# A change to a kernel

A Trainium2 kernel in Tile. Each change is traced through the code before it is run; then its result is given, and at the end why.

## The inputs

From the reference program:

~~~python
D_MODEL = 1024
BATCH = 1
SEQ = 1024
DEPTH = 1
MIX_WIDTH = D_MODEL
GDN_WIDTH = MIX_WIDTH // 2
GDN_HEAD_DIM = 64
GDN_HEADS = GDN_WIDTH // GDN_HEAD_DIM
GDN_CHUNK = 64
CONV_K = 5
SGU_WIDTH = MIX_WIDTH - GDN_WIDTH
SGU_GROUPS = 4
SGU_GROUP_DIM = SGU_WIDTH // SGU_GROUPS
SGU_CHUNK = 128
FF_DIM = 4 * D_MODEL
EPS = 1e-6
SPLIT_SIZES = (GDN_WIDTH, GDN_WIDTH, GDN_WIDTH, GDN_WIDTH,
               GDN_HEADS, GDN_HEADS, GDN_HEADS, GDN_HEADS,
               SGU_WIDTH, SGU_WIDTH)
SPLIT_POINTS = tuple(int(s) for s in np.cumsum(SPLIT_SIZES)[:-1])
IN_COLS = sum(SPLIT_SIZES)
kernel_name = "hybrid_gdn_sgu_encoder_block"
_first_inputs = setup_inputs
_narrow_inputs = setup_inputs
~~~

The reference program's inputs, by name, type and shape:

~~~text
x: float32 [1, 1024, 1024]
norm_mix: float32 [1, 1024]
w_in: float32 [1, 1024, 3104]
conv_w: float32 [1, 5, 1536]
a_log_fwd: float32 [1, 8]
dt_bias_fwd: float32 [1, 8]
a_log_bwd: float32 [1, 8]
dt_bias_bwd: float32 [1, 8]
gdn_norm: float32 [1, 64]
sgu_v_norm: float32 [1, 4, 128]
sgu_w: float32 [1, 4, 128, 128]
sgu_b: float32 [1, 4, 128]
sgu_out_norm: float32 [1, 4, 128]
w_out: float32 [1, 1024, 1024]
norm_ffn: float32 [1, 1024]
w_ff1: float32 [1, 1024, 4096]
w_ff2: float32 [1, 4096, 1024]
norm_final: float32 [1024]
~~~

## The kernel

This version passes the check below. Parts that the changes do not touch are left out, as marked.

~~~python
import math
from contextlib import ExitStack
import numpy as np
import concourse.bass as bass
import concourse.tile as tile
from concourse import mybir
from concourse._compat import with_exitstack
F32 = mybir.dt.float32
F32R = mybir.dt.float32r
I32 = mybir.dt.int32
AF = mybir.ActivationFunctionType
ALU = mybir.AluOpType
AX = mybir.AxisListType
PSUM = bass.MemoryType.PSUM
DRAM = bass.MemoryType.DRAM
P = 128
S = 1024
D = 1024
NT = D // P
NB = S // P
NH = 8
DH = 64
# ... lines 23 to 29 stand in the diff
    def head(self):
        while self.q:
            gen, at = self.q[0]
            if self.cost is None:
                self.ready = max(self.ready, at)
                self.cost = next(gen, None)
            while callable(self.cost) and self.cost():
                self.cost = next(gen, None)
            if self.cost is not None:
                break
            self.q.pop(0)
        return self.cost
class Kern:
    AHEAD = 4.0
    def __init__(self, tc, ctx, a, out):
# ... lines 45 to 51 stand in the diff
        w, end = cost.split(), ready
        for e, c in zip(w[::2], w[1::2]):
            if e == "lat":
                end = ready = ready + float(c)
                continue
            self.t[e] = max(self.t[e], ready) + float(c)
            end = max(end, self.t[e] + 0.2)
            if chain or e == "pe":
                ready = self.t[e] + 0.2
        return end
    def step(self, lane, chain=True):
        self.end = lane.ready = self.tick(lane.cost, lane.ready, chain)
        gen = lane.q[0][0]
        lane.cost = next(gen, None)
# ... lines 66 to 72 left out
    def run(self, *main, until=lambda: False):
        m = Lane()
        m.q = [(g, 0.0) for g in main]
        while not until():
            if main and m.head() is None:
                return
            lanes = [l for l in self.lanes.values() if isinstance(l.head(), str)]
            go = next((l for l in lanes if self.start(l) <= self.t["pe"]), None)
            if go is None and isinstance(m.cost, str):
                m.ready = self.t["pe"]
                self.step(m, False)
                continue
            if go is None:
                if not lanes:
                    assert not main and not any(l.q for l in self.lanes.values())
                    return
                go = min(lanes, key=self.start)
                self.t["pe"] = max(self.t["pe"], self.start(go))
            self.step(go)
    def idle(self, *lanes):
# ... lines 93 to 101 stand in the diff
        nc.gpsimd.tensor_tensor(out, in_, self.mhalf.broadcast_to(list(out.shape)), ALU.pow)
    def mm3(self, ps, lh, ll, rh, rl, start, stop):
        mm = self.nc.tensor.matmul
# ... lines 105 to 129 stand in the diff
        self.convw = sm[:, 8:68].rearrange("p (c t) -> p c t", t=5)
        self.sgub = sm[:, 68:72]
        self.nffn = sm[:, 72:80]
        self.ogain = sm[:, 80:84]
        self.gdng = sm[:, 84:85]
        self.mhalf = cp.tile([P, 1], F32, name="mhalf")
        nc.vector.memset(self.mhalf, -0.5)
        gr = cp.tile([P, 2, 16], F32, name="gater")
        nc.sync.dma_start(gr, a["gatep"].partition_broadcast(P))
        self.alog, self.dtb = gr[:, 0], gr[:, 1]
        self.cg = cp.tile([P, 2, NPAIR, NB, 2], F32, name="cg")
        self.eg = cp.tile([P, 2, NPAIR, NB, 2], F32, name="eg")
        self.kd = cp.tile([P, 2, NPAIR, NB, 2], F32, name="kd")
# ... lines 143 to 157 stand in the diff
        tb = slice(b * P, (b + 1) * P)
        for dt in dts:
# ... lines 160 to 216 stand in the diff
                f(*args)
        w = load(*items[0])
        for it, (kind, p, j) in enumerate(items):
            nxt = None
            if kind == "q":
                n = p * 3 + j - 2
                yield lambda: n < 0 or n in self.taps
                for h in range(2):
                    yield "pe 5.2 dve .6" + (" act 1 pool 2.3" if h else "")
                    if h == 0:
                        x = self.cvp.tile([P, S + 4], F32, tag="cx", name="cx", bufs=2)
                        nc.gpsimd.memset(x[:, 0:2], 0.0)
                        nc.gpsimd.memset(x[:, S + 2:S + 4], 0.0)
                    else:
                        nxt = load(*items[it + 1])
                    ps = self.psd()
                    th = slice(h * 512, h * 512 + 512)
                    for dt in range(NT):
                        self.mm3(ps, w[:, 0, dt], w[:, 1, dt], self.xh[dt][:, th], self.xl[dt][:, th],
                                 dt == 0, dt == NT - 1)
                    late.append((self.evac_qkv, ps, x, h, p, j))
# ... lines 238 to 254 stand in the diff
    def evac_qkv(self, ps, x, h, p, j):
        self.nc.vector.tensor_tensor(x[:, 2 + h * 512:514 + h * 512], ps, self.rrow[:, h * 512:h * 512 + 512],
                                     ALU.mult)
        if h == 1:
            self.side(f"conv{(p * 3 + j) % 2}", self.conv(p, j, x))
    def evac_sgu(self, ps, uv, i, g, h):
        b = h * 4 + i
# ... lines 262 to 281 stand in the diff
        nc.vector.tensor_tensor(s2, s, s, ALU.mult)
        nc.vector.tensor_scalar(e, s2, 1.0 / 17, 1.0 / 15, ALU.mult, ALU.add)
        nc.vector.tensor_tensor(e, e, s2, ALU.mult)
        for k in (13, 11, 9, 7, 5, 3):
            nc.vector.scalar_tensor_tensor(e, e, 1.0 / k, s2, ALU.add, ALU.mult)
# ... lines 287 to 329 stand in the diff
        acc = self.cvp.tile([P, S], F32, tag="ca", name="ca", bufs=2)
        cw = self.convw[:, p * 3 + j]
        nc.scalar.activation(acc, x[:, 0:S], AF.Copy, scale=cw[:, 0:1])
        for t in range(1, 5):
            yield "dve 1.2"
            nc.vector.scalar_tensor_tensor(acc, x[:, t:t + S], cw[:, t:t + 1], acc, ALU.mult, ALU.add)
        self.taps.add(p * 3 + j)
        yield "act 1.6"
        nc.scalar.activation(acc, acc, AF.Silu)
        if j < 2:
            n = self.cvp.tile([P, 2, 16], F32, tag="nrm", name="nrm", bufs=2)
# ... lines 341 to 347 stand in the diff
            tv = tok[:, h * 4:h * 4 + 4].rearrange("p b c -> p (b c)")
            nc.scalar.copy(tv, pt)
            if j < 2:
                nc.scalar.activation(pt, tv, AF.Square)
                nc.vector.tensor_reduce(n[:, 0, h * 8:h * 8 + 8], pt.rearrange("p (k d) -> p k d", d=DH), AX.X, ALU.add)
        if j < 2:
            yield "pool 3.3"
            self.rsqrt(n[:, 1], n[:, 0], mul=DH ** -0.5 if j == 0 else 1.0)
            yield "dve 1.1"
            tv = tok.rearrange("p b (t d) -> p (b t) d", d=DH)
            nc.vector.tensor_tensor(tv, tv, n[:, 1].unsqueeze(2).broadcast_to([P, 16, DH]), ALU.mult)
        nc.sync.dma_start(self.tok_d[p, j], tok.rearrange("p b c -> p (b c)"))
        for h in range(2 if j < 2 else 0):
            if h == 0:
# ... lines 362 to 368 stand in the diff
            nc.scalar.copy(self.cm[:, j, h * 512:h * 512 + 512], pt)
        self.ready[p] += 1
# ... lines 371 to 399 stand in the diff
            for w in (0, 1):
                yield "pe 1.4 dve 1.2"
                ps = self.psg()
                for b in range(NB):
                    for c in range(2):
                        ch = slice(b * P + c * 64, b * P + c * 64 + 64)
                        kq = cm[hh * 64:hh * 64 + 64]
                        nc.tensor.matmul(ps[c * 64:c * 64 + 64, b * 64:b * 64 + 64], kq[:, 1, ch], kq[:, w, ch],
                                         start=True, stop=True)
                pv = ps.rearrange("p (b i) -> p b i", i=64)
                for r in range(2):
                    dst = (n5 if w else A5)[:, r, :, hh]
                    nc.vector.tensor_tensor(dst, pv, n5[:, 0, :, hh] if r == w == 0 else dst, ALU.mult)
        self.gram += 1
        nc.sync.dma_start(self.a_d[p], A.rearrange("p u i -> p (u i)"))
        X = tkp.tile([P, 32, 32], F32, tag="lane", name="lane")
        for q in range(4):
            yield "dve 1.2"
# ... lines 418 to 423 stand in the diff
        nc.vector.tensor_copy(bu, self.beta[:, :, p].rearrange("p r b t -> p r (b t)"))
        nc.vector.transpose(bl, bu.rearrange("p r u -> p (r u)"))
        nc.vector.scalar_tensor_tensor(X, X, -1.0, bl.unsqueeze(1).broadcast_to([P, 32, 32]), ALU.mult, ALU.mult)
# ... lines 427 to 433 stand in the diff
            nc.vector.tensor_tensor(X[:, k + 1:32, 0:k], X[:, k + 1:32, 0:k], tv, ALU.add)
        yield "dve 2.6"
        nc.vector.memset(X.rearrange("p c r -> p (c r)")[:, 0:1024:33], 1.0)
        nc.vector.tensor_tensor(X, X, bl.unsqueeze(2).broadcast_to([P, 32, 32]), ALU.mult)
        V = tkp.tile([P, U, 32], F32, tag="V", name="V")
        VT = tkp.tile([P, U, 32], F32, tag="VT", name="VT")
        nc.vector.transpose(V.rearrange("p u c -> p c u"), X)
        yield "dve 1.2"
        nc.vector.transpose(VT.rearrange("p u r -> p r u"), X.rearrange("p c r -> p r c"))
        yt = tkp.tile([P, U, 32], F32, tag="lane", name="yt")
        for g in range(2):
            yield "pe 1.2 act 1"
            py = self.psg()
# ... lines 447 to 453 stand in the diff
                               py[q * 32:q * 32 + 32])
        yield "pe 2 act 2"
        T = self.tbd
        ph = self.psg()
        for q in (1, 3):
            qs = slice(q * 32, q * 32 + 32)
            q0 = slice(q * 32 - 32, q * 32)
            for u in range(16):
                nc.tensor.matmul(ph[q0, u * 32:u * 32 + 32], yt[qs, u], V[qs, u], start=True, stop=True)
                nc.tensor.matmul(ph[qs, u * 32:u * 32 + 32], V[qs, 16 + u], yt[qs, 16 + u], start=True, stop=True)
            for s_, r, o in ((q0, 0, 32), (qs, 1, 0)):
                nc.scalar.mul(T[s_, r * 16:r * 16 + 16, o:o + 32], ph[s_].rearrange("p (u j) -> p u j", j=32), -1.0)
        for q in range(4):
            yield "act 1.1"
            qs = slice(q * 32, q * 32 + 32)
            o = 32 * (q % 2)
# ... lines 470 to 483 stand in the diff
        u, v = uv[:, :, 0:P], uv[:, :, P:2 * P]
        n4 = [P, 4, P]
        def scaled(x):
            yield "act .5 dve .6"
            sq = self.psg().rearrange("p (b c) -> p b c", c=P)
            nc.scalar.activation(sq, x, AF.Square)
            n = sp.tile([P, 2, 4], F32, tag="sn", name="sn", bufs=2)
            nc.vector.tensor_reduce(n[:, 0], sq, AX.X, ALU.add)
            yield "pool 1.2"
            self.rsqrt(n[:, 1], n[:, 0], 1.0 / P)
            nc.gpsimd.tensor_tensor(x, x, n[:, 1].unsqueeze(2).broadcast_to(n4), ALU.mult)
# ... lines 495 to 511 left out
    def groups(self, p):
        for i, b in enumerate((0, 7, 1, 6, 2, 5, 3, 4)):
            self.side(f"g{(p * NB + i) % 3}", self.group(p, b))
    def state(self, p):
        if p not in self.st:
            sp = self.scanp
            self.st[p] = dict(MT=sp.tile([P, NB, 2, P], F32, tag="MT", name="MT"),
                              Pst=sp.tile([P, NB, 2, 2, DH], F32, tag="Pst", name="Pst"),
                              QT=sp.tile([P, NB, 2, P], F32, tag="QT", name="QT"),
                              oacc=sp.tile([P, NB, P], F32, tag="oacc", name="oacc"), done=set())
        return self.st[p]
    def group(self, p, b):
        nc, gp = self.nc, self.groupp
        yield lambda: p < 2 or p - 2 in self.normed
        yield "lat 4"
        st = self.state(p)
        Tr, Ar, Kr = (x[self.gi % len(x)] for x in self.ring)
        self.gi += 1
        qk = gp.tile([P, 2, 2, DH], F32, tag="qk", name="qk", bufs=3)
        vke = gp.tile([P, 2, 3, DH], F32, tag="vke", name="vke", bufs=3)
        tv = self.tok_d[p].rearrange("j p (b c) -> p j b c", c=P)
        nc.sync.dma_start(qk.rearrange("p j t d -> p j (t d)"), tv[:, 0:2, b])
        nc.sync.dma_start(vke[:, :, 0], tv[:, 2, b].rearrange("p (t d) -> p t d", d=DH))
        for src, dst in ((self.t_d, Tr), (self.a_d, Ar)):
            td = src[p].rearrange("p (r b t i) -> p r b t i", r=2, b=NB, t=2)
            for c in range(2):
                h = slice(c * 64, c * 64 + 64)
# ... lines 539 to 564 left out
        for l, ps in ((Kr, pp), (Ar, pa)):
# ... lines 566 to 589 left out
    def scan(self, p):
        nc = self.nc
        NC = 2 * NB
        ready = lambda b: lambda: p in self.st and {b, NB - 1 - b} <= self.st[p]["done"]
        yield ready(0)
        yield "dve .4"
        sp, st = self.scanp, self.st[p]
        s = sp.tile([P, NC, 2, DH], F32, tag="S", name="S", bufs=1)
# ... lines 598 to 630 left out
    def norm(self, p, oa):
        nc, sp = self.nc, self.scanp
        yield "act .5 dve .6 act .5 dve .6"
        z = sp.tile([P, NB, P], F32, tag="zp", name="zp", bufs=1)
# ... lines 635 to 641 left out
        self.rsqrt(n[:, 1], n[:, 0], 1.0 / DH)
        yield "dve 2.2"
        ok = oa.rearrange("p b (t d) -> p (b t) d", d=DH)
        nc.vector.tensor_tensor(ok, ok, n[:, 1].unsqueeze(2).broadcast_to([P, 16, DH]), ALU.mult)
        nc.vector.tensor_tensor(oa, oa, z, ALU.mult)
        yield from self.to_cm(oa, self.gdng, "A", p)
        self.normed.add(p)
    def to_cm(self, t, gain, *key):
        nc = self.nc
        yield lambda: self.mixes > 0
        for h in range(2):
# ... lines 653 to 659 stand in the diff
                nc.tensor.transpose(pt[:, i * P:i * P + P], t[:, h * 4 + i], self.ident)
            nc.scalar.activation(m[:, 0, hs], pt, AF.Copy, scale=gain)
            nc.vector.scalar_tensor_tensor(m[:, 1, hs], pt, gain, m[:, 0, hs].bitcast(F32), ALU.mult, ALU.subtract)
        self.done.add(key)
    def mix_b(self, g, after=()):
# ... lines 665 to 680 stand in the diff
        for it, (keys, h) in enumerate(todo):
            hs = slice(h * 512, h * 512 + 512)
            yield lambda: all(k in self.done for k in keys)
            mix = [self.mix[k] for k in keys]
            for b in range(NB):
                yield "pe 1.28 dve .6" + (" act 1 dve 1.2" if b == 3 else "")
                if b == 3 and it + 1 < len(todo):
                    nxt = load(*todo[it + 1])
                tb = slice(b * P, (b + 1) * P)
                ps = self.psd()
# ... lines 691 to 697 left out
    def phase3(self):
        nc, a, x1 = self.nc, self.a, self.x1
        with ExitStack() as ctx:
            xp = self.pool("xf", 1, ctx, reuse_waits="tile")
            wp = self.pool("wf", 1, ctx, reuse_waits="tile")
            ps = self.pool("ps3", 1, ctx, space=PSUM)
            ps1 = lambda: ps.tile([P, 512], F32, tag="f1", name="psf1", bufs=4)
            ps2 = lambda: ps.tile([P, 512], F32, tag="f2", name="psf2", bufs=4)
            ss = xp.tile([P, 2, NB], F32, name="ss2")
# ... lines 707 to 714 left out
            xh = [xp.tile([P, S], F32R, name=f"fh{dt}") for dt in range(NT)]
            xl = [xp.tile([P, S], F32R, name=f"fl{dt}") for dt in range(NT)]
            for h in range(2):
                hs = slice(h * 512, h * 512 + 512)
                for dt in range(NT):
                    pt = ps1()
                    for i in range(4):
                        nc.tensor.transpose(pt[:, i * P:i * P + P], x1[h * 4 + i][:, dt * P:(dt + 1) * P], self.ident)
                    g = self.nffn[:, dt:dt + 1]
                    nc.scalar.activation(xh[dt][:, hs], pt, AF.Copy, scale=g)
                    nc.vector.scalar_tensor_tensor(xl[dt][:, hs], pt, g, xh[dt][:, hs].bitcast(F32), ALU.mult,
                                                   ALU.subtract)
            CH = 4
            for c in range(NF // CH):
# ... lines 729 to 735 stand in the diff
                        pf = ps1()
                        for dt in range(NT):
                            ds = slice(dt * P, (dt + 1) * P)
                            self.mm3(pf, w[:, 0, ds], w[:, 1, ds], xh[dt][:, hs], xl[dt][:, hs], dt == 0, dt == NT - 1)
                        r = wp.tile([P, 512], F32, tag="relu", name="relu", bufs=2)
                        nc.scalar.activation(r, pf, AF.Relu)
                        nc.vector.tensor_tensor(r, r, r, ALU.mult)
                        nc.scalar.copy(f[:, 0, hs], r)
                        nc.vector.tensor_tensor(f[:, 1, hs], r, f[:, 0, hs].bitcast(F32), ALU.subtract)
# ... lines 745 to 751 stand in the diff
                        for i in range(CH):
                            self.mm3(pf, ff[i][:, 0, tb], ff[i][:, 1, tb], w2[i][:, 0], w2[i][:, 1], i == 0, i == CH - 1)
                        nc.vector.scalar_tensor_tensor(x1[b][:, ns], pf, r4[:, b:b + 1], x1[b][:, ns], ALU.mult,
                                                       ALU.add)
            nf = wp.tile([P, D], F32, tag="nf", name="nf", bufs=1)
            nc.sync.dma_start(nf, a["nfin"].partition_broadcast(P))
            fs = xp.tile([P, 2, NB], F32, name="fs")
            for b in range(NB):
                nc.scalar.activation(scr(), x1[b], AF.Square, accum_out=fs[:, 0, b:b + 1])
                self.rsqrt(fs[:, 1, b:b + 1], fs[:, 0, b:b + 1], 1.0 / D)
                nc.vector.scalar_tensor_tensor(x1[b], x1[b], fs[:, 1, b:b + 1], nf, ALU.mult, ALU.mult)
                nc.sync.dma_start(self.out[b], x1[b])
    def scratch(self):
        dp = self.pool("scratch", 1, space=DRAM)
        self.z_d = dp.tile([NB, P, 512], F32, name="z_d")
        self.rs_d = dp.tile([S], F32, name="rs_d")
        self.row_d = dp.tile([2, 3, 64, 64], F32, name="row_d")
        self.tok_d = dp.tile([NPAIR, 3, P, NB * P], F32, name="tok_d")
        self.a_d = dp.tile([NPAIR, P, 32 * 64], F32, name="a_d")
        self.t_d = dp.tile([NPAIR, P, 32 * 64], F32, name="t_d")
        self.sg_d = dp.tile([NB, P, 4, P], F32, name="sg_d")
    def build(self):
# ... lines 774 to 800 stand in the diff
        self.st, self.mix, self.mixes, self.done, self.normed = {}, {}, 0, set(), set()
        self.groupp = gp = self.pool("groupp", 2, right, **R)
        self.scanp = self.pool("scanp", 2, right, **R)
        self.ring, self.gi = [], 0
        for nm, k in (("Tr", 3), ("Ar", 3), ("Kr", 3)):
            self.ring.append([gp.tile([P, 2, 2, P], F32, name=f"{nm}{i}", bufs=1) for i in range(k)])
        for i in range(3):
            for x in self.ring:
                nc.gpsimd.memset(x[i], 0.0)
# ... lines 810 to 825 stand in the diff
        right.close()
        left.close()
        pctx.close()
        self.phase3()
# ... lines 830 to 832 left out
def constants():
    i = np.arange(P)
    same = (i[:, None] // 64) == (i[None, :] // 64)
    f = np.float32
    j, k = i[:, None] % 64, np.arange(64)[None, :]
    pre = (same & (i[:, None] <= i[None, :])).astype(f)
# ... lines 839 to 857 stand in the diff
    r["ws"] = c(np.stack([dtile(np.concatenate([su[:, g * P:(g + 1) * P], sv[:, g * P:(g + 1) * P]], 1), 2)
                          for g in range(4)]))
    cw = A["conv_w"][0].reshape(5, 3, NPAIR, P).transpose(3, 2, 1, 0).reshape(P, 60)
    og = A["sgu_out_norm"][0].T
    r["small"] = c(np.concatenate([
        A["norm_mix"][0].reshape(NT, P).T, cw, A["sgu_b"][0].T, A["norm_ffn"][0].reshape(NT, P).T, og,
        np.tile(A["gdn_norm"][0], 2)[:, None]], 1))
    r["gatep"] = c(np.stack([np.concatenate([A["a_log_fwd"][0], A["a_log_bwd"][0]]),
                             np.concatenate([A["dt_bias_fwd"][0], A["dt_bias_bwd"][0]])]))
    r["sgug"] = c(A["sgu_v_norm"][0].reshape(-1))
    r["sguw"] = c(A["sgu_w"][0].transpose(2, 0, 1))
# ... lines 869 to 886 left out
~~~

## The check

Each version is built for the chip and then run in the instruction-level simulator with its race detector on. The run must end, and the outputs must be finite and agree with the reference within bounds. A version can fail by a data race, a semaphore race, a deadlock, NaN or inf, wrong values, a read of memory that it has not written, or a refusal by the build. The simulator fills memory that was never written with NaN and refuses most reads of bytes that still belong to an earlier tile. Tile gives a tile its slot at its first write; tiles of one tag take their slots in the order in which the code first writes them, while other ready work may be reordered; a deadlock over slots is found when the kernel is built. The race detector takes semaphore waits and drains, with what follows from them, as order. Queue order serves between TensorE's matmuls and transposes, except in the row-tile case below; on another engine it does not order a compute instruction's write after an earlier compute instruction's read, whatever the distance. It also counts as data races, when nothing orders them, two engines on one PSUM bank and 32-partition quadrant, reads included; two matmuls from different row tiles of one tiling mode into one bank and quadrant; and two Pool instructions in which different Q7 cores both read or both write the same 16 partitions, the cores being counted from each operand's start partition. A wait on an engine's compute instruction covers its earlier compute instructions. Most reads of SBUF or PSUM bytes last written under another tensor's name are refused, padding included.

## Change 1, to the kernel above

~~~diff
--- before.py
+++ after.py
@@ -23,7 +23,6 @@
 NPAIR = NH // 2
 NF = 32
 EPS = 1e-6
-DBG = {}
 class Lane:
     def __init__(self):
         self.q, self.cost, self.ready = [], None, 0.0
@@ -45,7 +44,7 @@
         self.tc, self.nc, self.ctx, self.a, self.out = tc, tc.nc, ctx, a, out
         self.t = dict(pe=0.0, dve=0.0, act=0.0, pool=0.0)
         self.end = 0.0
-        self.lanes = {k: Lane() for k in ("scan", "norm", "chunk", "conv0", "conv1", "g0", "g1", "g2", "sgu", "mix")}
+        self.lanes = {k: Lane() for k in ("scan", "norm", "gate", "chunk", "prep", "conv0", "conv1", "g0", "g1", "g2", "sgu", "mix")}
     def side(self, lane, *gens):
         self.lanes[lane].q += [(g, self.end) for g in gens]
     def tick(self, cost, ready, chain=True):
@@ -93,9 +92,6 @@
         return lambda: not any(self.lanes[k].head() for k in lanes)
     def pool(self, name, bufs=1, ctx=None, **kw):
         return (ctx or self.ctx).enter_context(self.tc.tile_pool(name=name, bufs=bufs, **kw))
-    def dbg(self, name, ap):
-        if name in DBG:
-            self.nc.sync.dma_start(DBG[name], ap)
     def rsqrt(self, out, in_, scale=1.0, mul=1.0):
         nc = self.nc
         nc.gpsimd.tensor_scalar(in_, in_, scale / mul ** 2, EPS / mul ** 2, ALU.mult, ALU.add)
@@ -105,25 +101,24 @@
         mm(ps, lh, rh, start=start, stop=False)
         mm(ps, lh, rl, start=False, stop=False)
         mm(ps, ll, rh, start=False, stop=stop)
-    def load_w(self, src, shape, raw_pool, w_pool, tag="w"):
+    def load_w(self, src, raw, w, lo):
         nc = self.nc
-        raw = raw_pool.tile([P] + shape, F32, tag="raw", name="raw", bufs=2)
         nc.sync.dma_start(raw, src)
-        w = w_pool.tile([P, 2] + shape, F32R, tag=tag, name="w", bufs={"w": 3, "wo": 4, "w1": 2, "w2": 5, "sguw": 1}[tag])
         nc.scalar.copy(w[:, 0], raw)
-        lo = nc.gpsimd if tag in ("w", "sguw") else nc.vector
         lo.tensor_tensor(w[:, 1], raw, w[:, 0].bitcast(F32), ALU.subtract)
         return w
+    def load_in(self, src, shape):
+        raw = self.rawp.tile([P] + shape, F32, tag="raw", name="raw")
+        w = self.wp.tile([P, 2] + shape, F32R, tag="w", name="w")
+        return self.load_w(src, raw, w, self.nc.gpsimd)
     def consts(self):
         nc, a = self.nc, self.a
         cp = self.cp = self.pool("const")
-        c = cp.tile([P, 128 * 5 + 64 * 3], F32, name="cst")
+        c = cp.tile([P, 128 + 64 * 3], F32, name="cst")
         nc.sync.dma_start(c, a["cst"])
         self.ident = c[:, 0:128]
-        self.tri = [c[:, 128:256], c[:, 256:384]]
-        self.half = [c[:, 384:512], c[:, 512:640]]
-        self.mask_a = c[:, 640:768].rearrange("p (r i) -> p r i", i=64)
-        self.i64 = c[:, 768:832]
+        self.mask_a = c[:, 128:256].rearrange("p (r i) -> p r i", i=64)
+        self.i64 = c[:, 256:320]
         sm = cp.tile([P, 8 + 60 + 4 + 8 + 4 + 1], F32, name="smallc")
         nc.sync.dma_start(sm, a["small"])
         self.nmix = sm[:, 0:8]
@@ -143,15 +138,18 @@
         self.gl = cp.tile([P, NPAIR, NB, 2, 2], F32, name="gl")
         self.beta = cp.tile([P, 2, NPAIR, NB, 2], F32, name="beta")
         self.rstd = cp.tile([P, NB], F32, name="rstd")
-    def load_x(self, dt, xp, rawp):
+    def load_x(self, dt, xp):
         nc = self.nc
-        raw = rawp.tile([P, S], F32, tag="raw", name="xraw")
-        nc.sync.dma_start(raw, self.a["xT"][dt])
+        raw = self.rawp.tile([P, S], F32, tag="raw", name="xraw")
         h = xp.tile([P, S], F32R, name=f"xh{dt}")
         l = xp.tile([P, S], F32R, name=f"xl{dt}")
         g = self.nmix[:, dt:dt + 1]
-        nc.scalar.activation(h, raw, AF.Copy, scale=g)
-        nc.vector.scalar_tensor_tensor(l, raw, g, h.bitcast(F32), ALU.mult, ALU.subtract)
+        k = 2 if dt == 0 else 1
+        for i in range(k):
+            s = slice(i * S // k, (i + 1) * S // k)
+            nc.sync.dma_start(raw[:, s], self.a["xT"][dt][:, s])
+            nc.scalar.activation(h[:, s], raw[:, s], AF.Copy, scale=g)
+            nc.vector.scalar_tensor_tensor(l[:, s], raw[:, s], g, h[:, s].bitcast(F32), ALU.mult, ALU.subtract)
         self.xh.append(h)
         self.xl.append(l)
     def tok_mm(self, ps, b, w, dts):
@@ -160,57 +158,54 @@
             wd = w[dt // 4]
             self.mm3(ps, self.xh[dt][:, tb], self.xl[dt][:, tb], wd[:, 0, dt % 4], wd[:, 1, dt % 4],
                      dt == 0, dt == NT - 1)
-    def z_gates(self, xp, gp, zp):
-        nc, a, rawp, wp = self.nc, self.a, self.rawp, self.wp
-        gt = zp.tile([P, NB, 32], F32, name="gt")
+    def first(self, xp):
+        nc, a = self.nc, self.a
+        N = 288
+        tmp = self.tkp.tile([P, 1024], F32, tag="V", name="tmp")
+        sml = self.tkp.tile([P, 1024], F32, tag="VT", name="sml")
+        ss = sml[:, 0:NB]
         acc = [self.psd() for _ in range(3)] + [self.psg() for _ in range(5)]
-        w1 = []
-        for dt in range(NT):
-            if dt % 4 == 0:
-                w1.append(self.load_w(a["wz"][1, dt // 4], [4, 272], rawp, wp))
-            self.load_x(dt, xp, rawp)
-            for b in range(NB):
-                self.tok_mm(acc[b][:, :272], b, w1, [dt])
-        w0 = [self.load_w(a["wz"][0, h], [4, 272], rawp, wp) for h in range(2)]
-        zraw = zp.tile([P, 2, NB, 272], F32, name="zraw")
-        for b in range(NB):
-            (nc.vector.tensor_copy if b % 2 else nc.scalar.copy)(zraw[:, 1, b], acc[b][:, :272])
-        ss = zp.tile([P, NB], F32, name="ss")
-        for b in range(NB):
-            xr = rawp.tile([P, D], F32, tag="raw", name="xtok")
+        w = []
+        def sumsq(b):
+            xr = self.rawp.tile([P, D], F32, tag="raw", name="xtok")
             nc.sync.dma_start(xr, a["x"][b])
             nc.scalar.activation(xr, xr, AF.Square, accum_out=ss[:, b:b + 1])
+        for dt in range(NT):
+            if dt in (0, 2, 5):
+                k = 2 if dt == 0 else 3
+                t = self.load_in(a["wz1"][:, dt:dt + k], [k, N])
+                w += [t[:, :, i] for i in range(k)]
+            self.load_x(dt, xp)
+            if dt >= 2:
+                sumsq(dt - 2)
+            for b in range(NB):
+                tb = slice(b * P, (b + 1) * P)
+                self.mm3(acc[b][:, :N], self.xh[dt][:, tb], self.xl[dt][:, tb], w[dt][:, 0], w[dt][:, 1],
+                         dt == 0, dt == NT - 1)
+        sumsq(6)
+        sumsq(7)
+        self.rsqrt(self.rstd, ss, 1.0 / D)
+        gt = tmp[:, 0:256].rearrange("p (b c) -> p b c", b=NB)
         for b in range(NB):
-            pz = self.psd()
-            self.tok_mm(pz[:, :272], b, w0, range(NT))
-            nc.vector.tensor_copy(zraw[:, 0, b], pz[:, :272])
-        self.rsqrt(self.rstd, ss, 1.0 / D)
-        rst = self.psg()
-        nc.tensor.transpose(rst[:NB, :P], self.rstd, self.ident)
-        rsr = zp.tile([NB, P], F32, name="rsr")
-        nc.vector.tensor_copy(rsr, rst[:NB, :P])
-        nc.sync.dma_start(self.rs_d.rearrange("(b t) -> b t", t=P), rsr)
-        self.rrow = gp.tile([P, S], F32, name="rrow")
-        nc.sync.dma_start(self.rrow, self.rs_d.partition_broadcast(P))
-        nc.vector.tensor_tensor(gt, zraw[:, 1, :, 240:272], self.rstd.unsqueeze(2).broadcast_to([P, NB, 32]), ALU.mult)
-        for b in range(NB):
-            zt = zp.tile([P, 512], F32, tag="zt", name="zt", bufs=2)
-            nc.scalar.activation(zt[:, 0:272], zraw[:, 0, b], AF.Silu, scale=self.rstd[:, b:b + 1])
-            nc.scalar.activation(zt[:, 272:512], zraw[:, 1, b, :240], AF.Silu, scale=self.rstd[:, b:b + 1])
-            nc.sync.dma_start(self.z_d[b], zt)
-        self.gates(gt, zp)
+            nc.vector.tensor_scalar(gt[:, b], acc[b][:, 256:288], self.rstd[:, b:b + 1], None, ALU.mult)
+            self.evac_z(acc[b], b, 1)
+        return gt, tmp, sml
+    def evac_z(self, ps, b, h):
+        nc = self.nc
+        z = self.sgup.tile([P, 256], F32, tag="zt", name="zt")
+        nc.scalar.activation(z, ps[:, 0:256], AF.Silu, scale=self.rstd[:, b:b + 1])
+        nc.sync.dma_start(self.z_d[b, :, h * 256:h * 256 + 256], z)
     def project(self):
         nc = self.nc
         late, self.taps, self.uv = [], set(), 2
-        cms = {}
         qkv = lambda p: [("q", p, j) for j in range(3)]
         items = []
         for p in range(NPAIR):
-            items += qkv(p) + [("s", p, 0)]
+            items += qkv(p) + [("z", 0, 0)] * (p == 0) + [("s", p, 0)]
         def load(kind, p, j):
             if kind == "q":
-                return self.load_w(self.a["wqkv"][p * 3 + j], [NT, P], self.rawp, self.wp)
-            return [self.load_w(self.a["ws"][p, h], [4, 256], self.rawp, self.wp) for h in range(2)]
+                return self.load_in(self.a["wqkv"][p * 3 + j], [NT, P])
+            return [self.load_in(self.a["ws"][p, h] if kind == "s" else self.a["wz0"][h], [4, 256]) for h in range(2)]
         def flush(n):
             while len(late) > n:
                 f, *args = late.pop(0)
@@ -238,17 +233,18 @@
                     flush(1)
             else:
                 for h in range(2):
-                    yield lambda: self.uv > 0
+                    if kind == "s":
+                        yield lambda: self.uv > 0
                     for i in range(4):
                         yield "pe 2.6 act .4" + (" act 1 pool 2.3" if h and i == 1 else "")
-                        if i == 0:
+                        if i == 0 and kind == "s":
                             self.uv -= 1
                             uv = self.sgup.tile([P, 4, 256], F32, tag="uv", name="uv", bufs=2)
                         if h and i == 1 and it + 1 < len(items):
                             nxt = load(*items[it + 1])
                         ps = self.psd()
                         self.tok_mm(ps[:, :256], h * 4 + i, w, range(NT))
-                        late.append((self.evac_sgu, ps, uv, i, p, h))
+                        late.append((self.evac_sgu, ps, uv, i, p, h) if kind == "s" else (self.evac_z, ps, h * 4 + i, 0))
                         flush(1)
             w = nxt
         flush(0)
@@ -262,20 +258,31 @@
         self.nc.scalar.activation(uv[:, i], ps[:, :256], AF.Gelu, scale=self.rstd[:, b:b + 1])
         if i == 3:
             self.side("sgu", self.sgu(g, h, uv))
-    def gates(self, gt, gp):
+    def gates(self, gt, tmp, sml):
         nc = self.nc
         n = [P, NB, 16]
+        sums = self.tkp.tile([P, 4, P], F32, tag="lane", name="sums")
+        nc.sync.dma_start(sums, self.a["sums"])
+        carve = lambda i: tmp[:, 256 + i * 128:384 + i * 128]
+        e, t, s, s2 = (carve(i).rearrange("p (b c) -> p b c", b=NB) for i in range(4))
+        yield "pe .2 dve .2 lat 4"
+        rst = self.psg()
+        nc.tensor.transpose(rst[:NB, :P], self.rstd, self.ident)
+        rsr = sml[:NB, 128:256]
+        nc.vector.tensor_copy(rsr, rst[:NB, :P])
+        nc.sync.dma_start(self.rs_d.rearrange("(b t) -> b t", t=P), rsr)
+        nc.sync.dma_start(self.rrow, self.rs_d.partition_broadcast(P))
+        yield "act 4"
         ba = self.beta
-        e = gp.tile(n, F32, name="ge")
         for r in range(2):
             nc.scalar.activation(ba[:, r].rearrange("p q b t -> p b q t"),
                                  gt[:, :, r * 8:r * 8 + 8].rearrange("p b (q t) -> p b q t", t=2), AF.Sigmoid)
-        t = gp.tile(n, F32, name="gtt")
+        ea = sml[:, 8:24]
+        nc.scalar.activation(ea, self.alog, AF.Exp)
         nc.vector.tensor_tensor(t, gt[:, :, 16:32], self.dtb.unsqueeze(1).broadcast_to(n), ALU.add)
         nc.scalar.activation(e, t, AF.Abs)
         nc.scalar.activation(e, e, AF.Exp, scale=-1.0)
-        s = gp.tile(n, F32, name="gs")
-        s2 = gp.tile(n, F32, name="gs2")
+        yield "dve 5"
         nc.vector.tensor_scalar(s2, e, 2.0, None, ALU.add)
         nc.vector.reciprocal(s, s2)
         nc.vector.tensor_tensor(s, s, e, ALU.mult)
@@ -287,43 +294,44 @@
         nc.vector.scalar_tensor_tensor(e, e, 1.0, s, ALU.add, ALU.mult)
         nc.vector.tensor_scalar(t, t, 0.0, None, ALU.max)
         nc.vector.scalar_tensor_tensor(t, e, 2.0, t, ALU.mult, ALU.add)
-        ea = gp.tile([P, 16], F32, name="ea")
-        nc.scalar.activation(ea, self.alog, AF.Exp)
         nc.vector.scalar_tensor_tensor(t, t, -1.0, ea.unsqueeze(1).broadcast_to(n), ALU.mult, ALU.mult)
+        yield "pe .6 dve .3"
         pc = self.psg()
         for r in range(2):
             g = t[:, :, r * 8:r * 8 + 8].rearrange("p b (q t) -> p q b t", t=2)
-            nc.tensor.matmul(pc[:, r * 64:r * 64 + 64], self.tri[r], g, start=True, stop=True)
+            nc.tensor.matmul(pc[:, r * 64:r * 64 + 64], sums[:, r], g, start=True, stop=True)
         for r in range(2):
             g = t[:, :, r * 8:r * 8 + 8].rearrange("p b (q t) -> p q b t", t=2)
             for c in range(2):
-                nc.tensor.matmul(pc[:, 128 + (r * 2 + c) * 64:192 + (r * 2 + c) * 64], self.half[c], g,
+                nc.tensor.matmul(pc[:, 128 + (r * 2 + c) * 64:192 + (r * 2 + c) * 64], sums[:, 2 + c], g,
                                  start=True, stop=True)
         v = lambda x: x.rearrange("p r q b t -> p r (q b t)")
         w = pc[:, 0:128].rearrange("p (r k) -> p r k", r=2)
         nc.vector.tensor_copy(v(self.cg), w)
-        nc.scalar.activation(v(self.eg), v(self.cg), AF.Exp)
         tot = pc[:, 128:384].rearrange("p (r c k) -> p r c k", r=2, c=2)
         for c in range(2):
             h = slice(c * 64, c * 64 + 64)
             nc.vector.tensor_tensor(v(self.kd)[h], tot[h, :, c], v(self.cg)[h], ALU.subtract)
-        nc.scalar.activation(v(self.kd), v(self.kd), AF.Exp)
         for r in range(2):
             h = slice(r * 64, r * 64 + 64)
             nc.scalar.activation(self.gl[h].rearrange("p q b t c -> p (q b t) c"),
                                  tot[h, r].rearrange("p c k -> p k c"), AF.Exp)
+        yield "pe .1 dve .4 lat 2"
         pt = self.psg()
         nc.tensor.transpose(pt[:, :P], self.cg.rearrange("p r q b t -> p (r q b t)"), self.ident)
-        row = gp.tile([P, 2, 64], F32, name="cgrow")
+        row = tmp[:, 768:896].rearrange("p (c i) -> p c i", c=2)
         nc.vector.tensor_copy(row, pt[:, :P].rearrange("p (c i) -> p c i", c=2))
-        neg = gp.tile([P, 2, 64], F32, name="cgneg")
+        neg = tmp[:, 896:1024].rearrange("p (c i) -> p c i", c=2)
         nc.vector.tensor_scalar(neg[64:128], row[64:128], -1.0, None, ALU.mult)
+        for c in range(2):
+            for k, src in enumerate((row[0:64], neg[64:128], row[64:128])):
+                nc.sync.dma_start(self.row_d[c, k], src[:, c])
         self.ncg = self.cp.tile([P, 2, NPAIR, NB, 2], F32, name="ncg")
         nc.vector.tensor_copy(self.ncg[:, 0], self.cg[:, 0])
         nc.vector.tensor_scalar(self.ncg[:, 1], self.cg[:, 1], -1.0, None, ALU.mult)
-        for c in range(2):
-            for k, src in enumerate((row[0:64], neg[64:128], row[64:128])):
-                nc.sync.dma_start(self.row_d[c, k], src[:, c])
+        nc.scalar.activation(v(self.eg), v(self.cg), AF.Exp)
+        nc.scalar.activation(v(self.kd), v(self.kd), AF.Exp)
+        self.side("prep", *(self.prep(p) for p in range(NPAIR)))
     def conv(self, p, j, x):
         nc = self.nc
         yield "act 1.1"
@@ -341,7 +349,7 @@
         for h in range(2):
             yield "pe .5 act .5" + (" act .5 dve .6" if j < 2 else "")
             if h == 0:
-                tok = self.tkp.tile([P, NB, P], F32, tag="tok", name="tok", bufs=2)
+                tok = self.tkx.tile([P, NB, P], F32, tag="tok", name="tok", bufs=2)
             pt = self.psg()
             for b in range(4):
                 nc.tensor.transpose(pt[:, b * P:(b + 1) * P], acc[:, (h * 4 + b) * P:(h * 4 + b + 1) * P], self.ident)
@@ -362,7 +370,7 @@
                 yield lambda: self.gram == p
             yield "pe .5 act .5"
             if self.cmp != p:
-                self.cmp, self.cm = p, self.tkp.tile([P, 2, S], F32, tag="cm", name="cm")
+                self.cmp, self.cm = p, self.tkx.tile([P, 2, S], F32, tag="cm", name="cm")
             pt = self.psg()
             for b in range(4):
                 nc.tensor.transpose(pt[:, b * P:(b + 1) * P], tok[:, h * 4 + b], self.ident)
@@ -371,29 +379,39 @@
         if self.ready[p] == 3:
             self.side("chunk", self.stage1(p, self.cm))
     def prep(self, p):
-        nc, tkp = self.nc, self.tkp
-        n = tkp.tile([P, 32, 64], F32, tag="n", name="n")
-        A = tkp.tile([P, 32, 64], F32, tag="A", name="A")
-        ps = slice(p * 16, p * 16 + 16)
-        for c in range(2):
-            h = slice(c * 64, c * 64 + 64)
-            rd = self.row_d[c, :, ps].rearrange("r k i -> r (k i)")
-            nc.sync.dma_start(n[h].rearrange("p (r u) i -> p r (u i)", r=2), rd[0:2].partition_broadcast(64))
-            nc.sync.dma_start(A[h, 16:32].rearrange("p u i -> p (u i)"), rd[2].partition_broadcast(64))
+        nc, tkp = self.nc, self.tkx
         b16 = lambda x: x.rearrange("p b t -> p (b t)").unsqueeze(2).broadcast_to([P, 16, 64])
-        bm = lambda m: m.unsqueeze(1).broadcast_to([P, 16, 64])
-        for v, part, m in ((n[:, 0:16], self.ncg[:, 0, p], 0), (n[:, 16:32], self.ncg[:, 1, p], 0),
-                           (A[:, 16:32], self.cg[:, 1, p], 1)):
+        rows = slice(p * 16, p * 16 + 16)
+        def load(v, k):
+            for c in range(2):
+                nc.sync.dma_start(v[c * 64:c * 64 + 64].rearrange("p u i -> p (u i)"),
+                                  self.row_d[c, k, rows].rearrange("k i -> (k i)").partition_broadcast(64))
+        def decay(v, part, m):
             nc.gpsimd.tensor_tensor(v, v, b16(part), ALU.subtract)
             nc.scalar.activation(v, v, AF.Abs)
             nc.scalar.activation(v, v, AF.Exp, scale=-1.0)
-            nc.gpsimd.tensor_tensor(v, v, bm(self.mask_a[:, m]), ALU.mult)
-        self.nA = n, A
+            nc.gpsimd.tensor_tensor(v, v, self.mask_a[:, m].unsqueeze(1).broadcast_to([P, 16, 64]), ALU.mult)
+        yield lambda: self.gram >= p
+        yield "lat 4"
+        A = tkp.tile([P, 32, 64], F32, tag="A", name="A")
+        load(A[:, 16:32], 2)
+        yield "pool 1.9 act 2 pool 2.3"
+        decay(A[:, 16:32], self.cg[:, 1, p], 1)
+        yield lambda: self.nfree >= p
+        yield "lat 3"
+        n = tkp.tile([P, 32, 64], F32, tag="n", name="n")
+        for r in range(2):
+            load(n[:, r * 16:r * 16 + 16], r)
+        for r in range(2):
+            yield "pool 1.9 act 2 pool 2.3"
+            decay(n[:, r * 16:r * 16 + 16], self.ncg[:, r, p], 0)
+        self.nA[p] = n, A
     def stage1(self, p, cm):
         nc, tkp = self.nc, self.tkp
         U = 32
+        yield lambda: p in self.nA
         yield "lat .1"
-        n, A = self.nA
+        n, A = self.nA[p]
         n5 = n.rearrange("p (r b t) i -> p r b t i", r=2, b=NB)
         A5 = A.rearrange("p (r b t) i -> p r b t i", r=2, b=NB)
         for hh in range(2):
@@ -418,6 +436,10 @@
             qs = slice(q * 32, q * 32 + 32)
             o = 32 * (q % 2)
             nc.vector.transpose(X[qs], n[qs, :, o:o + 32].rearrange("p u j -> p j u"))
+        yield "act 1"
+        nod = tkp.tile([P, U, 32], F32, tag="nod", name="nod")
+        nc.scalar.copy(nod, n[:, :, 32:64])
+        self.nfree += 1
         yield "dve 2"
         bl = tkp.tile([P, 32], F32, tag="bl", name="bl")
         bu = tkp.tile([P, 2, 16], F32, tag="bu", name="bu")
@@ -427,7 +449,7 @@
         for k in range(30, 0, -1):
             yield "dve .8"
             m = 31 - k
-            t = tkp.tile([P, 240], F32, tag="lt", name="lt", bufs=2)
+            t = tkp.tile([P, 240], F32, tag="lt", name="lt")
             tv = t[:, :m * k].rearrange("p (c r) -> p c r", r=k)
             nc.vector.tensor_tensor(tv, X[:, k:k + 1, 0:k].broadcast_to([P, m, k]),
                                     X[:, k + 1:32, k:k + 1].broadcast_to([P, m, k]), ALU.mult)
@@ -447,7 +469,7 @@
             for u in range(16):
                 for q in (0, 2):
                     nc.tensor.matmul(py[q * 32 + 32:q * 32 + 64, u * 32:u * 32 + 32],
-                                     n[q * 32:q * 32 + 32, g * 16 + u, 32:64], VT[q * 32:q * 32 + 32, g * 16 + u],
+                                     nod[q * 32:q * 32 + 32, g * 16 + u], VT[q * 32:q * 32 + 32, g * 16 + u],
                                      start=True, stop=True)
             for q in (1, 3):
                 nc.scalar.copy(yt[q * 32:q * 32 + 32, g * 16:g * 16 + 16].rearrange("p u r -> p (u r)"),
@@ -470,14 +492,12 @@
             nc.scalar.copy(T[qs, 0:16, o:o + 32], V[qs, 0:16])
             nc.scalar.copy(T[qs, 16:32, o:o + 32], VT[qs, 16:32])
         nc.sync.dma_start(self.t_d[p], T.rearrange("p u i -> p (u i)"))
-        if p + 1 < NPAIR:
-            yield "pool 12"
-            self.prep(p + 1)
     def sgu_init(self):
         nc, sp = self.nc, self.sgup
         self.sgv = sp.tile([P, 512], F32, name="sgv")
         nc.sync.dma_start(self.sgv, self.a["sgug"].partition_broadcast(P))
-        self.sgw = self.load_w(self.a["sguw"], [4, P], self.rawp, sp, tag="sguw")
+        raw = self.rawp.tile([P, 4, P], F32, tag="raw", name="raw")
+        self.sgw = self.load_w(self.a["sguw"], raw, sp.tile([P, 2, 4, P], F32R, name="sgw"), nc.gpsimd)
     def sgu(self, g, h, uv):
         nc, sp = self.nc, self.sgup
         gv, ws = self.sgv, self.sgw
@@ -653,7 +673,7 @@
             yield "pe .5 act .5 dve .7"
             if h == 0:
                 self.mixes -= 1
-                m = self.mix[key] = self.outp.tile([P, 2, S], F32R, tag="mix", name="mix", bufs=4)
+                m = self.mix[key] = self.mixp.tile([P, 2, S], F32R, tag="mix", name="mix", bufs=4)
             pt = self.psg()
             hs = slice(h * 512, h * 512 + 512)
             for i in range(4):
@@ -665,16 +685,27 @@
         yield lambda: all(k in self.mix for k in after)
         yield lambda: self.mixes > 0
         yield "lat 4"
-        t = self.outp.tile([P, NB, P], F32, tag="tmp", name="sgt", bufs=2)
+        t = self.mixp.tile([P, NB, P], F32, tag="tmp", name="sgt", bufs=2)
         self.nc.sync.dma_start(t, self.sg_d[:, :, g].rearrange("b t c -> t b c"))
         yield from self.to_cm(t, self.ogain[:, g:g + 1], "B", g)
     def outproj(self, *rounds):
-        nc, op = self.nc, self.outp
+        nc, tkx, tkp = self.nc, self.tkx, self.tkp
+        yield self.idle("conv0", "conv1", "chunk")
+        yield "lat .1"
+        t = [tkx.tile([P, 2, D], F32, tag=k, name="x1") for k in ("cm", "n", "A")]
+        self.x1 = [t[b // 2][:, b % 2] for b in range(6)] + [tkx.tile([P, D], F32, tag="tok", name="x1", bufs=2) for _ in range(2)]
+        for b in range(NB):
+            nc.sync.dma_start(self.x1[b], self.a["x"][b])
+        raw = tkp.tile([P, 4, 512], F32, tag="tbd", name="raw")
+        count = [0]
         def load(keys, h):
             ws = []
             for k, i in keys:
+                c = count[0] % 4
+                count[0] += 1
+                w = tkp.tile([P, 2, 512], F32R, tag=("V", "VT", "lane", "nod")[c], name="wo")
                 src = self.a["wo"][i + (4 if k == "B" else 0)][:, h * 512:h * 512 + 512]
-                ws.append(self.load_w(src, [512], op, op, tag="wo"))
+                ws.append(self.load_w(src, raw[:, c], w, nc.vector))
             return ws
         todo = [(keys, h) for keys in rounds for h in range(2)]
         w = load(*todo[0])
@@ -729,7 +760,8 @@
                 ff = []
                 for i in range(CH):
                     ft = c * CH + i
-                    w = self.load_w(a["w1"][ft].rearrange("p t f -> p (t f)"), [D], wp, wp, tag="w1")
+                    w = self.load_w(a["w1"][ft].rearrange("p t f -> p (t f)"), wp.tile([P, D], F32, tag="raw", name="raw", bufs=2),
+                                    wp.tile([P, 2, D], F32R, tag="w1", name="w1", bufs=2), nc.vector)
                     f = wp.tile([P, 2, S], F32R, tag="ff", name="ff", bufs=5)
                     for h in range(2):
                         hs = slice(h * 512, h * 512 + 512)
@@ -745,7 +777,9 @@
                     ff.append(f)
                 for n in range(2):
                     ns = slice(n * 512, n * 512 + 512)
-                    w2 = [self.load_w(a["w2"][c * CH + i][:, ns], [512], wp, wp, tag="w2") for i in range(CH)]
+                    w2 = [self.load_w(a["w2"][c * CH + i][:, ns], wp.tile([P, 512], F32, tag="raw", name="raw", bufs=2),
+                                      wp.tile([P, 2, 512], F32R, tag="w2", name="w2", bufs=5), nc.vector)
+                          for i in range(CH)]
                     for b in range(NB):
                         tb = slice(b * P, (b + 1) * P)
                         pf = ps2()
@@ -774,27 +808,26 @@
         nc, a = self.nc, self.a
         self.scratch()
         self.consts()
-        pctx, left, right, zctx = ExitStack(), ExitStack(), ExitStack(), ExitStack()
+        pctx, left, side, right = ExitStack(), ExitStack(), ExitStack(), ExitStack()
         ps = self.pool("ps", 1, pctx, space=PSUM)
         self.psd = lambda: ps.tile([P, 512], F32, tag="d", name="psd", bufs=3)
         self.psg = lambda: ps.tile([P, 512], F32, tag="g", name="psg", bufs=5)
-        R = dict(side="right", reuse_waits="tile")
+        L, R = dict(reuse_waits="tile"), dict(side="right", reuse_waits="tile")
         xp = self.pool("xg", 1, right, **R)
-        gp = self.gp1 = self.pool("gatesp", 1, right, **R)
+        self.rrow = self.pool("rowp", 1, right, **R).tile([P, S], F32, name="rrow")
         self.rawp = self.pool("rawp", 2, right, **R)
         self.wp = self.pool("wp", 3, right, **R)
-        zp = self.pool("zp", 1, zctx)
+        self.tkx = self.pool("tkx", 1, **L)
+        self.tkp = self.pool("tkp", 1, left, **L)
+        self.cvp = self.pool("cvp", 1, side, **L)
+        self.sgup = self.pool("sgup", 1, side, **L)
         self.xh, self.xl = [], []
-        self.z_gates(xp, gp, zp)
-        zctx.close()
-        self.cvp = self.pool("cvp", 1, left, reuse_waits="tile")
-        self.tkp = self.pool("tkp", 1, left, reuse_waits="tile")
-        self.sgup = self.pool("sgup", 1, left, reuse_waits="tile")
+        self.gram, self.nfree, self.nA, self.cmp, self.ready = 0, 0, {}, -1, [0] * NPAIR
+        self.side("gate", self.gates(*self.first(xp)))
         self.sgu_init()
-        self.tbd = self.tkp.tile([P, 32, 64], F32, name="tbd")
+        self.tbd = self.tkp.tile([P, 32, 64], F32, tag="tbd", name="tbd")
         nc.gpsimd.memset(self.tbd, 0.0)
-        self.prep(0)
-        self.gram, self.cmp, self.ready = 0, -1, [0] * NPAIR
+        self.t.update(dve=2.0, act=4.0, pool=3.0)
         self.run(self.project())
         right.close()
         right = ExitStack()
@@ -810,16 +843,11 @@
         for p in range(NPAIR):
             self.groups(p)
             self.side("scan", self.scan(p))
-        self.run(until=self.idle("conv0", "conv1", "sgu", "chunk"))
-        left.close()
-        left = ExitStack()
-        xp = self.pool("x1p", 1, reuse_waits="tile")
-        self.x1 = [xp.tile([P, D], F32, name=f"x1_{b}") for b in range(NB)]
-        self.outp = self.pool("outp", 1, left, reuse_waits="tile")
+        self.run(until=self.idle("conv0", "conv1", "sgu"))
+        side.close()
+        self.mixp = self.pool("mixp", 1, left, **L)
         self.mixes = 4
         self.side("mix", self.mix_b(0), self.mix_b(1), self.mix_b(2, [("A", 1)]), self.mix_b(3))
-        for b in range(NB):
-            nc.sync.dma_start(self.x1[b], a["x"][b])
         A = lambda *p: [("A", i) for i in p]
         B = lambda *g: [("B", i) for i in g]
         self.run(self.outproj(B(0, 1), A(0, 1), B(2, 3), A(2, 3)))
@@ -839,19 +867,19 @@
     suf = (same & (i[:, None] >= i[None, :])).astype(f)
     h0 = np.repeat((i[:, None] < 64).astype(f), P, 1)
     return np.ascontiguousarray(np.concatenate([
-        np.eye(P, dtype=f), pre, suf, h0, 1 - h0,
-        (j <= k).astype(f), (j >= k).astype(f),
-        (j == k).astype(f)], 1))
+        np.eye(P, dtype=f), (j <= k).astype(f), (j >= k).astype(f), (j == k).astype(f)], 1)), \
+        np.ascontiguousarray(np.stack([pre, suf, h0, 1 - h0], 1))
 def layouts(i):
     A = {k: np.asarray(v) for k, v in i.items()}
     c = np.ascontiguousarray
     x = A["x"][0]
     w = A["w_in"][0]
-    r = {"cst": constants()}
+    r = dict(zip(("cst", "sums"), constants()))
     r["x"] = c(x.reshape(NB, P, D))
     r["xT"] = c(x.T.reshape(NT, P, S))
     dtile = lambda m, n: c(m.reshape(n, NT // n, P, -1).transpose(0, 2, 1, 3))
-    r["wz"] = c(np.stack([dtile(w[:, 1536 + 272 * h:1808 + 272 * h], 2) for h in range(2)]))
+    r["wz0"] = dtile(w[:, 1536:1792], 2)
+    r["wz1"] = dtile(w[:, 1792:2080], 1)[0]
     r["wqkv"] = c(np.stack([dtile(w[:, j * 512 + p * P:j * 512 + (p + 1) * P], 1)[0]
                             for p in range(NPAIR) for j in range(3)]))
     su, sv = w[:, 2080:2592], w[:, 2592:3104]
~~~

### Trace

1. The hunks, in order.
- `DBG`/`dbg` removed; lanes `gate` and `prep` added.
- `load_w` takes ready tiles; `load_in` uses `raw` (2 slots) and `w` (3 slots).
- `consts`: `cst` is 320 columns; the sum matrices move to input `sums`.
- `load_x`: the first tile goes in halves.
- `z_gates` becomes `first` (N=288, 8 PSUM banks, `tmp`/`sml` on tags V/VT) plus `evac_z` (tag `zt`).
- `project` gains a `z` item of two weight tiles.
- `gates` is now a generator on carved scratch, ending in `side("prep", ...)`.
- `conv`: `tok`, `cm` move to `tkx`.
- `prep` becomes a generator gated by `gram`, `nfree`; `stage1` waits on `nA`, adds `nod`, and gives `lt` one slot.
- `outproj` waits for conv and chunk lanes, then puts x1 on tags cm/n/A/tok and weights on V/VT/lane/nod/tbd.
- `phase3`: tiles made inline. `build`: pools reordered; the `until` no longer names `chunk`.
- Host layouts `wz0`, `wz1`, `sums`.

2. Do the columns match? `wz1` is 1792:2080, that is 256 z columns plus 32 gate columns; `dtile(...,1)[0]` gives [128, 8, 288]. Loads at dt 0, 2, 5 take k = 2, 3, 3, so `w` has 8 entries from 3 tiles, exactly 3 slots. `wz0` is [2,128,4,256], matching `load_in(..., [4,256])`. `evac_z` with h=1 writes z_d columns 256:512 and the `z` item writes 0:256. All of z_d is covered. `np.stack([pre, suf, h0, 1-h0], 1)` is [128,4,128], and `sums[:, r]`, `sums[:, 2+c]` pick the old tri and half.

3. `first`: acc takes 3 `d` banks and 5 `g` banks, with 288 fp32 = 1152 bytes in each. Each bank has a single accumulation group, start at dt=0, stop at dt=7. `sumsq` runs for b = 0..5 at dt 2..7, then 6 and 7: all eight columns of `ss` are written before `rsqrt`. VectorE and ScalarE read the same acc bank in turn; Tile serializes same-bank pairs on different engines.

4. Scratch overlap. `tmp`: gt 0:256, e/t/s/s2 256:768, row 768:896, neg 896:1024. `sml`: ss 0:8, ea 8:24, rsr 128:256. Nothing overlaps. `neg[64:128]` alone is written and alone is read. Rows 0 to 63 of neg are never touched.

5. Does anything claim V, VT or lane before `gates` is finished with tmp, sml, sums? `stage1` waits `p in self.nA`, set only by `prep`, which `gates` queues in its last statement. Closed.

6. Is `rrow` written in the trace before `evac_qkv` reads it? The gate lane is ready at 0.0 and its first cost is `pe .2`. The first q half costs 5.2, and its evacuation is only flushed after the second half, since `flush(1)` keeps one. The gate step, whose continuation issues the `rrow` DMA, comes before that.

7. Weight slots at z to s: z holds two `w` tiles, and at h=1, i=1 two s tiles are loaded, four on three slots. Is there a cycle? The second s tile waits for z's `w[0]`, whose last reader is the matmul at h=1, i=3. Those matmuls need only psd banks, freed by `evac_z`, which needs `zt`, freed by a DMA. None needs the s tile, and other ready work may be placed ahead of the waiting copy. It costs a stall, with no cycle. q to s (1+2) and s to q (2+1) fit.

8. `prep`/`stage1`: A(p) is allocated after `gram >= p`, and the `a_d` DMA that last reads A follows `self.gram += 1` with no yield between. n(p) is allocated after `nfree >= p`, raised right after `nod` copies `n[:, :, 32:64]`, and the later matmuls read `nod`. For p=0 both conditions are 0>=0. For p=3, stage1(2) raises both to 3. There is no cycle with conv's `self.gram == p`.

9. Row tiles for `nod`: q=0 writes partitions 32..63 and q=2 writes 96..127, so different row tiles never share a quadrant.

10. `outproj` storage: cm, n, A are 8 KiB each, as is [2,1024] fp32, and tok has two 4 KiB slots. conv and chunk lanes are idle first, so their readers are already traced, and the tile release waits on them. `raw` on tag tbd is 4*512 = 2048 words, equal to 32*64. Each round loads two weights; count gives V,VT, then lane,nod, then V,VT. Current and next never share a tag. x1 lies in `tkx`, outside `left`, so it survives to `phase3`.

11. Pool stack: tkx, tkp(left), cvp and sgup(side); `side.close()`, then mixp on left. Last in, first out holds. Space: tkx 32, tkp about 25.2 and mixp 40 KiB replace x1p 32 and outp 60 KiB, roughly 5 KiB more, partly repaid by 2 KiB of constants. The group pools are partly unprinted, so the total cannot be formed.

12. Dropping `chunk` from `until`: what waited through it? `to_cm` needs `mixes > 0`, set after that run, and `normed.add(p)` follows `to_cm`. So before the change groups(2), groups(3) could not be traced until every stage1 had written `t_d`. Now mixes=4 lets A0 and A1 through while chunk still works. `group` itself has only `p < 2 or p - 2 in self.normed` before reading `t_d[p]` and `a_d[p]`; a read traced before the write would meet NaN.

13. Cost model check for that. stage1 is about 70 to 80 µs of chained steps (30 of them at about 1.0). Starting near 50, the four end near 130, 210, 290, 370. `project` costs about 230 of TensorE time, so it ends no earlier than 230. groups(2) needs groups(0), scan(0) and norm(0) after that, roughly 300 or later. groups(3) needs norm(1) and its place behind groups(2), roughly 350 to 390. conv(3) waits for `gram == 3`, and mixes are freed only after `project` and conv(3). The costs of group and scan are left out, so this order is not settled; groups(3) against `t_d[3]` is the tight one.

14. Weighing: layouts, slots, tag reuse and PSUM all close. The riskiest new access is `t_d[3]` in `group`, guarded only by `normed`, with modelled time behind it; next is the unprinted space total. Neither is shown to fail by the printed lines. The forecast is a pass, with an unwritten DRAM read as the main alternative.

Verdict before the run: it passes the check (chance of passing: 66 in 100).

### Result

The version produced NaN or inf.

~~~text
NonfiniteError: t_d_62 has 16384 nan elements, 100%
~~~

## Trying a fix

Step 12 found it: `group` reads `t_d[p]` guarded only by `normed`. The 16384 NaN are one read's 64 x 2 x 2 x 64 elements; the message names no pair. A repair must order every pair's reads after its `t_d` store is traced; `a_d` and `tok_d` precede that.

~~~diff
--- before.py
+++ after.py
@@ -493,4 +493,5 @@
             nc.scalar.copy(T[qs, 16:32, o:o + 32], VT[qs, 16:32])
         nc.sync.dma_start(self.t_d[p], T.rearrange("p u i -> p (u i)"))
+        self.solved.add(p)
     def sgu_init(self):
         nc, sp = self.nc, self.sgup
@@ -543,5 +544,5 @@
     def group(self, p, b):
         nc, gp = self.nc, self.groupp
-        yield lambda: p < 2 or p - 2 in self.normed
+        yield lambda: p in self.solved and (p < 2 or p - 2 in self.normed)
         yield "lat 4"
         st = self.state(p)
@@ -824,4 +825,5 @@
         self.xh, self.xl = [], []
         self.gram, self.nfree, self.nA, self.cmp, self.ready = 0, 0, {}, -1, [0] * NPAIR
+        self.solved = set()
         self.side("gate", self.gates(*self.first(xp)))
         self.sgu_init()
~~~

The set gains `p` only after the `t_d[p]` store is traced, so Tile orders all reads of the pair behind it. The chunk, prep and conv lanes wait for no group, scan or norm, so the new wait closes no cycle, and `outproj` already waits for chunk. The space total is unchanged, and the run had reached this read in simulation. A later fault in `outproj` or the changed order of lanes remains possible. Chance of passing: 85 in 100.

The patched version passed the check.

The run confirms that the added condition removes the unwritten read; the patched version was not run on a chip. The patch cures the fault and gives up only issuing a pair's `group` work before its solve. Naming `"chunk"` again in `until` would order pairs 2 and 3 but lose that overlap. The 64 x 2 x 2 x 64 split rests partly on left-out lines of `group`. "guarded only by `normed`" fits pairs 2 and 3; pairs 0 and 1 had no guard in `group`.

## Why change 1 failed

Tile takes dependencies from the access history in traced order, so a load traced first has no store to wait for. In the passing kernel `"chunk"` in `until` preceded `self.mixes = 4`, which `to_cm` and then `normed` need; the victim is likely pair 2 or 3. A chip would be harmed too: the load takes whatever HBM held before.

The trace in hindsight. Step 12 found the exact path: "a read traced before the write would meet NaN". Step 13 then let modelled time stand in for a guard. Its own figures overlap: groups(3) "roughly 350 to 390" against a fourth `stage1` ending near 370. Nothing printed orders them, and the cost strings choose issue order without checking data.

Recounted with the 0.2 per link in `tick`, one `stage1` is about 70 µs of chain before contention: four grams near 3 each, four transposes at 1.4, thirty steps at 1.0, the rest about 22. Four in series from 45 to 50 end near 325 or later, while `project` costs about 229 of TensorE time. By the model, the chunk lane is thus still busy when `mixes` is set. The recount ends that lane earlier than step 13 did, so by itself it does not show which read came first; the costs of `group` and `scan` that would settle it are left out.

Step 14 called this the riskiest access, yet forecast a pass. The lost `"chunk"` barrier, with no condition on `t_d` in `group`, should have decided it. Step 11's doubt about space did not come about: the patched version built and passed.

To carry over. When a change removes a lane from an `until=self.idle(...)` barrier in a generator-scheduled Tile kernel, list each tile or DRAM scratch whose writer ran in that lane and check that something still has its reader traced after the write: a condition, another barrier, or the order of the code in one generator or lane. An estimate of modelled time is no such guarantee.
